# A change to a kernel

A Trainium2 kernel in raw Bass. Each change is traced through the code before it is run; then its result is given, and at the end why.

## The inputs

From the reference program:

~~~python
D_MODEL = 1024
BATCH = 1
SEQ = 512
DEPTH = 2
WINDOWS = (128, 512, 2048)
DILATIONS = (1, 4, 16)
N_GROUPS = 3
HEADS_PER_GROUP = 8
HEAD_DIM = 128
N_ATTN_HEADS = N_GROUPS * HEADS_PER_GROUP
ATTN_OUT_WIDTH = HEADS_PER_GROUP * HEAD_DIM
QKV_WIDTH = N_GROUPS * 3 * HEADS_PER_GROUP * HEAD_DIM
NUM_BUCKETS = 32
MAX_DISTANCE = 2048
LRU_WIDTH = D_MODEL
LRU_BLOCKS = 4
LRU_BLOCK_WIDTH = LRU_WIDTH // LRU_BLOCKS
LRU_CONV_WIDTH = 4
LRU_C = 8.0
D_FF = 3 * D_MODEL
FFN_CONV_WIDTH = 3
RMS_EPS = 1e-6
NEG_INF = -1e30
N_ATTN_LAYERS = (DEPTH + 1) // 2
N_LRU_LAYERS = DEPTH // 2
HEAD_DIM_2 = 64
Q_BLOCK = 128
ROPE_THETA = 10000.0
EPS = 1e-6
NSA_HEADS = 8
NSA_KV_GROUPS = 2
NSA_CMP_LEN = 32
NSA_CMP_STRIDE = 16
NSA_CMP_HIDDEN = 128
NSA_SEL_LEN = 64
NSA_SEL_TOPK = 16
NSA_WINDOW = 512
FORCE_SCORE = 1e9
NSA_WIDTH = NSA_HEADS * HEAD_DIM_2
NSA_KV_WIDTH = NSA_KV_GROUPS * HEAD_DIM_2
FOX_HEADS = 8
FOX_WIDTH = FOX_HEADS * HEAD_DIM_2
MEM_LEN = 256
MEM_HEADS = 4
N_BRANCH = 3
def setup_inputs(seed=0):
    out = dict(first_inputs(seed))
    for name, value in second_inputs(seed + 1).items():
        if name != "x":
            out[name + "_2"] = value
    return out
def setup_inputs(seed=0):
    import zlib
    import numpy as np
    out = dict(_drawn_inputs(seed))
    spreads = {}
    factors = {'lru_ga_b': 8.0,
     'lru_gx_b': 8.0,
     'mem_2': 2.729,
     'norm_g_2': 6.051,
     'mem_norm_g_2': 8.0,
     'nsa_q_norm_2': 8.0,
     'nsa_k_norm_2': 8.0,
     'cmp_pe_k_2': 8.0,
     'cmp_w1_k_2': 3.739,
     'cmp_w2_k_2': 3.663,
     'cmp_pe_v_2': 8.0,
     'fox_q_norm_2': 8.0,
     'fox_k_norm_2': 8.0,
     'mem_q_norm_2': 8.0,
     'mem_k_norm_2': 8.0}
    for name, (base, spread) in spreads.items():
        noise = np.random.default_rng([zlib.crc32(name.encode()), seed]).standard_normal(out[name].shape)
        drawn = base * np.exp(spread * noise) if base else spread * noise
        out[name] = __import__('jax').numpy.asarray(drawn.astype(out[name].dtype))
    for name, factor in factors.items():
        out[name] = (out[name] * factor).astype(out[name].dtype)
    return out
~~~

## The kernel

This version passes the check below. Parts that the changes do not touch are left out, as marked.

~~~python
from contextlib import ExitStack
import numpy as np
import concourse.bass as bass
from concourse import mybir
F32 = mybir.dt.float32
F32R = mybir.dt.float32r
BF16 = mybir.dt.bfloat16
I32 = mybir.dt.int32
ACT = mybir.ActivationFunctionType
ALU = mybir.AluOpType
AX_X = mybir.AxisListType.X
P = 128
T = 512
D = 1024
DC = D // P
TT = T // P
FC = 3 * D // P
NEG = -1.0e30
SLOTS = 3
EPS = 1e-6
# ... lines 21 to 24 left out
HD = 64
M = 256
MT = M // P
CMP_L, CMP_S = 32, 16
NC = T // CMP_S - 1
LAYER_COLS = 2 * DC + 9 + 2 * CMP_L + P + HD
C_NORM, C_MEMNORM, C_GAINS, C_PE, C_W2 = 0, DC, 2 * DC, 2 * DC + 9, 2 * DC + 9 + 2 * CMP_L
G_NSA_Q, G_CMP_K, G_SEL_K, G_WIN_K, G_FOX_Q, G_FOX_K, G_MEM_Q, G_MEM_K, G_FOX_BIAS = range(9)
# ... lines 33 to 38 stand in the diff
    def __init__(self, sem):
        self.sem, self.n, self.value, self.counted, self.engine = sem, 0, {}, False, None
    def on(self, instruction, key=None, by=1):
        instruction.then_inc(self.sem, by)
        if not self.counted:
            assert self.engine in (None, instruction.name), "events of one semaphore come from one engine"
            self.engine = instruction.name
        self.n += by
        self.value[key] = self.n
        return self.sem, self.n
    def __getitem__(self, key):
        return self.sem, self.value[key] if self.counted else 1
class Signals:
    def __init__(self, nc, ctx):
        self.every = []
        def new(name):
            self.every.append(Signal(ctx.enter_context(nc.semaphore(name))))
            return self.every[-1]
        self.unit_loaded = [new(f"unit_loaded_{s}") for s in range(SLOTS)]
        self.gains_loaded, self.ident_loaded = new("gains_loaded"), new("ident_loaded")
        self.x_loaded = [new(f"x_loaded_{k}") for k in range(DC // 2)]
        self.lru_loaded, self.taps_loaded = new("lru_cols_loaded"), new("taps_loaded")
        self.bias_loaded = [new(f"bias_loaded_{s}") for s in range(2)]
        self.consts_loaded = new("consts_loaded")
        self.w1_loaded, self.mem_loaded = new("cmp_w1_loaded"), new("mem_loaded")
        self.out_stored = new("out_stored")
        self.unit_hi, self.unit_split, self.post_added = new("unit_hi_done"), new("unit_split"), new("post_added")
        self.unit_multiplied = new("unit_multiplied")
        self.tokens_summed, self.factor_spread = new("tokens_summed"), new("factor_spread")
        self.logits_ready, self.turned = new("logits_ready"), new("turned")
        self.weighted, self.rows_turned = new("values_weighted"), new("rows_turned")
        self.rotated, self.compressed = new("rotated"), new("compressed")
        self.hi_done, self.squared = new("hi_done"), new("squared")
        self.wide_ready, self.bank_copied = new("factor_wide_ready"), new("bank_copied")
        self.exponentials, self.turned_out = new("exponentials_done"), new("turned_copied_out")
        self.rows_out, self.act_step = new("rows_copied_out"), new("function_applied")
        self.forget_biased = new("forget_biased")
        self.ones_set = new("ones_set")
        self.lo_done, self.factor_found = new("lo_done"), new("factor_found")
        self.evicted, self.residual_added = new("bank_evicted"), new("residual_added")
        self.squares_added, self.dve_step = new("squares_added"), new("vector_step_done")
        self.biased, self.maximum, self.normalized = new("logits_biased"), new("maximum_found"), new("rows_normalized")
        self.stored, self.roped = new("output_stored"), new("roped")
        self.prepared, self.gate_rows, self.short_turned_out = new("layer_prepared"), new("gate_rows_ready"), new("short_turned_copied_out")
        self.sums_read, self.gated = new("group_sums_read"), new("output_gated")
        self.widened = new("factor_widened")
class Counting:
    def __init__(self, name):
        self.name = name
    def op(self, *args, **kw):
# ... lines 89 to 95 left out
        self.nc, self.at = nc, at
    def take(self, name, shape, dt=F32):
        size = 2 if dt == BF16 else 4
        for n in shape[1:]:
            size *= n
        step = 512 if size >= 512 else 32
        self.at = -(-self.at // step) * step
        t = self.nc.alloc_sbuf_tensor_at(name, shape, dt, offset=self.at)
        self.at += -(-size // 32) * 32
        return t
class Factor:
    def __init__(self, area, name, n_tiles=TT, heads=False):
        self.by_token = area.take(f"{name}_by_token", [P, TT])
        self.wide = area.take(f"{name}_wide", [P, n_tiles * P])
# ... lines 110 to 116 stand in the diff
        self.n_tiles, self.n, self.banks, self.heads = n_tiles, n_tiles * P, banks, heads
        self.wide = r.wide[:, 0:n_tiles * P]
    def head_factor(self, heads):
        r, w = self.r, self.n_tiles * heads
        return (r.by_token if heads == 1 else r.by_head)[:, 0:w], r.by_square[heads][:, 0:w]
class Core:
    def __init__(self, nc, ctx, t):
        self.nc, self.t, self.s = nc, t, Signals(nc, ctx)
        self.bank = [ctx.enter_context(nc.psum_tensor(f"bank{b}", [P, T], F32)) for b in range(8)]
        a = Area(nc, 1152)
        self.w_raw = [a.take(f"w_raw{s}", [P, D]) for s in range(SLOTS)]
# ... lines 128 to 134 stand in the diff
        self.block_one(a.at)
        self.block_two(a.at)
        self.u = 0
    def block_one(self, at):
# ... lines 139 to 143 left out
        self.r = Factor(a, "factor")
# ... lines 145 to 150 left out
        self.v = [[a.take(f"v{s}{g}", [P, TT, P]) for g in range(GROUPS)] for s in range(2)]
# ... lines 152 to 167 left out
    def block_two(self, at):
        right = Area(self.nc, 219648)
        self.kk = right.take("consts", [P, CONST_COLS])
        self.cols = right.take("both_layers_cols", [P, 2, LAYER_COLS])
# ... lines 172 to 184 left out
        self.sel_v, self.win_v = a.take("sel_v", [P, TT, P]), a.take("win_v", [P, TT, P])
        self.mem_k, self.mem_v = a.take("mem_k", [P, 4, M]), a.take("mem_v", [P, MT, T])
        self.cmp_k = [a.take(f"cmp_k{j}", [P, NC]) for j in range(2)]
        self.at_st = [a.take(f"at_st{j}", [P, 6]) for j in range(6)]
        self.cmp_v = a.take("cmp_v", [NC, P])
        self.gate = a.take("gate_rows", [P, TT, 32])
        self.fox_base, self.fox_rhs = a.take("fox_base", [P, T], BF16), a.take("fox_rhs", [P, T], BF16)
        self.nsa_scale, self.nsa_minus = a.take("nsa_scale", [P, 8 * TT]), a.take("nsa_minus", [P, 8 * TT])
        self.mem_scale, self.mem_minus = a.take("mem_scale", [P, 4 * TT]), a.take("mem_minus", [P, 4 * TT])
        a.at = -(-a.at // 512) * 512
        late = a.at
        self.fb = a.take("fox_base_head", [P, 8, T], BF16)
        work = a.at
# ... lines 198 to 201 left out
        assert a.at == work
        self.ep_sq = [a.take(f"ep_sq{j}", [P, T]) for j in range(2)]
        self.ep_vt = [a.take(f"ep_vt{j}", [P, T]) for j in range(2)]
# ... lines 205 to 211 stand in the diff
        self.ep_wide = [Area(self.nc, a.at).take("ep_wide0", [P, T]), Area(self.nc, ropes).take("ep_wide1", [P, T])]
        self.mem_sq = [a.take(f"mem_square{j}", [P, M]) for j in range(2)]
        self.mem_r = Factor(a, "mem_factor", MT, heads=True)
# ... lines 215 to 221 stand in the diff
        self.ml, self.mh, self.mem = a.take("mem_lo", [P, DC, M], F32R), a.take("mem_hi", [P, DC, M], F32R), a.take("mem_in", [P, DC, M])
        a = Area(self.nc, 195072)
        self.z_sq = [a.take(f"z_square{j}", [P, T]) for j in range(DC)]
# ... lines 225 to 231 left out
        a = Area(self.nc, work)
        self.at_p = [a.take(f"at_p{j}", [P, T]) for j in range(3)]
        self.at_pt = [a.take(f"at_pt{j}", [P, T]) for j in range(3)]
        self.o_rows = [[a.take(f"o_rows{s}{j}", [P, TT, P]) for j in range(3)] for s in range(2)]
# ... lines 236 to 254 left out
    def memory_norm(self, layer):
        return Norm(("mem", layer), self.mem, self.cols[:, layer, C_MEMNORM:C_MEMNORM + DC], self.mh, self.ml, self.mem_sq, self.mem_r,
                    MT, banks=(4, 4), heads=True)
# ... lines 258 to 261 left out
    for layer in range(2):
# ... lines 263 to 267 left out
    for layer in range(2):
# ... lines 269 to 274 left out
def pe_unit(pe, c, key, jobs):
# ... lines 276 to 278 left out
    for out, tiles, start, stop in jobs:
        for n, (tile, rh, rl) in enumerate(tiles):
# ... lines 281 to 283 left out
            last = pe.matmul(out, lo[:, w], rh, start=False, stop=stop and n == len(tiles) - 1)
# ... lines 285 to 291 left out
def pe_together(pe, c, keys, outs, hi, lo, ready):
    first = c.u
    assert c.order[first:first + len(keys)] == keys
    for k in range(DC):
# ... lines 296 to 298 left out
        for u, out in enumerate(outs):
            if k == 0:
                pe.wait_ge(*c.s.unit_split[first + u])
# ... lines 302 to 304 left out
            last = pe.matmul(out, wl[:, w], hi[:, k, :], start=False, stop=k == DC - 1)
# ... lines 306 to 308 left out
def pe_sum_tokens(pe, c, bank, sq, n_tiles, first, last, key):
    for t in range(n_tiles):
        m = pe.matmul(bank[:, t:t + 1], sq[:, t * P:t * P + P], c.ones[:, 0:1], start=first and t == 0, stop=last, skip_group_check=True)
    c.s.tokens_summed.on(m, key)
def pe_spread(pe, c, bank, r, n_tiles, key):
    for t in range(n_tiles):
        m = pe.matmul(bank[:, t * P:t * P + P], r[:, t:t + 1].to_broadcast([P, P]), c.ident[:, :], is_transpose=True)
    c.s.factor_spread.on(m, key)
def pe_norm_sum(pe, c, z, k):
    pe.wait_ge(*c.s.squared[z.name, k])
    pe_sum_tokens(pe, c, c.bank[z.banks[0]], z.sq[k % len(z.sq)], z.n_tiles, k == 0, k == DC - 1, (z.name, k))
def pe_norm_spread(pe, c, z):
    pe.wait_ge(*c.s.factor_found[z.name])
    pe_spread(pe, c, c.bank[z.banks[1]], z.r.by_token, z.n_tiles, z.name)
# ... lines 323 to 332 left out
def pe_post_begin(pe, c, name):
    pe.wait_ge(*c.s.squares_added[name, DC - 1])
# ... lines 335 to 341 stand in the diff
        act.wait_ge(*c.s.tokens_summed[z.name, k - len(z.sq)])
    c.s.squared.on(act.activation(z.sq[k % len(z.sq)][:, 0:z.n], z.src[:, k, :], ACT.Square), (z.name, k))
def act_norm_wide(act, c, z):
    act.wait_ge(*c.s.factor_spread[z.name])
    c.s.wide_ready.on(act.activation(z.wide, c.bank[z.banks[1]][:, 0:z.n], ACT.Copy), z.name)
def dve_norm_chunk(dve, c, z, k):
# ... lines 348 to 362 stand in the diff
    d = step.on(dve.tensor_scalar(r.bitcast(I32), a.bitcast(I32), -1.0, float(0x5F3759DF), ALU.mult, ALU.add))
    for turn in range(3):
        dve.wait_ge(*d)
        d = step.on(dve.tensor_tensor(a, r, r, ALU.mult))
# ... lines 367 to 383 stand in the diff
    dve.wait_ge(*c.s.factor_found[z.name])
    c.s.dve_step.on(dve.tensor_tensor(r.by_square[1][:, 0:n], r.by_token[:, 0:n], r.by_token[:, 0:n], ALU.mult))
    d = c.s.dve_step.on(dve.tensor_copy(r.by_head[:, 0:2 * n].rearrange("p (t h) -> p t h", h=2), r.by_token[:, 0:n].unsqueeze(2).to_broadcast([P, n, 2])))
    dve.wait_ge(*d)
# ... lines 388 to 395 stand in the diff
    c.s.dve_step.on(dve.scalar_tensor_tensor(c.sq[k % 2][:, :], c.y[:, k, :], gain[:, k:k + 1], c.bank[6][:, :], ALU.mult, ALU.mult), (name, k))
def dve_post_chunk(dve, c, name, gain, k):
# ... lines 398 to 401 left out
def pool_post(pool, c, name):
    for k in range(DC):
        pool.wait_ge(*c.s.dve_step[name, k])
        c.s.post_added.on(pool.tensor_tensor(c.x[:, k, :], c.x[:, k, :], c.sq[k % 2][:, :], ALU.add), (name, k))
# ... lines 406 to 410 left out
def dve_norm_start(dve, c, z, post=None, gain=None):
    if post:
        dve_post_begin(dve, c, post, gain)
    for k in range(DC + 1):
        if post and k < DC:
            dve_post_chunk(dve, c, post, gain, k)
# ... lines 417 to 424 stand in the diff
        if n >= len(banks):
            pe.wait_ge(*c.s.bank_copied[name, n - len(banks)])
        for q in range(pieces):
            if ready and n == begun and ready(q):
                pe.wait_ge(*ready(q))
            pe_project(pe, c, keys[n * pieces + q], c.bank[banks[n % len(banks)]][:, :], hi, lo, q * DC, q == 0, q == pieces - 1)
def act_out(act, c, name, keys, banks, pieces=1):
    for n in range(DC):
        b = c.bank[banks[n % len(banks)]]
# ... lines 434 to 438 left out
def dve_out(dve, c, name):
    d = c.s.dve_step.on(dve.memset(c.acc[:, :], 0.0))
    for n in range(DC):
        dve.wait_ge(*d)
        dve.wait_ge(*c.s.squared[name, n])
        d = c.s.squares_added.on(dve.tensor_tensor(c.acc[:, :], c.acc[:, :], c.sq[n % 2][:, :], ALU.add), (name, n))
def residues(ap):
    return ap.rearrange("p (u r) -> p r u", r=DIL)
def in_order(ap, kind, g):
    return ap.rearrange("p (a b) -> p a b", a=TT) if g == 0 and kind != "q" else residues(ap)
# ... lines 449 to 468 left out
def pe_values_one(pe, c, a, r):
# ... lines 470 to 474 left out
    rows = [c.v[s][0][:, j, :] for j in range(TT)] + [c.v[s][1][:, r, :], c.v[s][2][:, r, :]]
# ... lines 476 to 536 left out
def act_attention_one(act, c, z):
    for h in range(HEADS):
# ... lines 539 to 542 left out
        for j in range(9):
            if h == 0 and j == 0:
                act_norm_start(act, c, z, lambda k: c.s.x_loaded[k // 2]["all"])
            if h == HEADS - 1 and j == 0:
                act.wait_ge(*c.s.prepared["decay"])
# ... lines 548 to 595 left out
def dve_attention_one(dve, c, z):
    scale = float(P) ** -0.5
# ... lines 598 to 600 left out
        for j, (kind, g) in enumerate(KINDS):
# ... lines 602 to 635 left out
    c.s.act_step.on(act.activation(e, e, ACT.Exp, scale=-1.0), name)
def dve_log_sigmoid(dve, c, out, v, w, name, key):
    e, z2, p = w
    step = c.s.dve_step
# ... lines 640 to 687 left out
def act_ffn(act, c, layer, z, post):
    act_norm_start(act, c, z, lambda k: c.s.post_added[post, k])
    for n in range(FC):
# ... lines 691 to 699 left out
        act.wait_ge(*c.s.dve_step["gated", layer, n])
# ... lines 701 to 707 left out
def dve_ffn(dve, c, layer, z, post, post_gain):
# ... lines 709 to 725 left out
        c.s.dve_step.on(dve.tensor_tensor(c.cv[s][:, :], c.cg[s][:, :], c.cv[s][:, :], ALU.mult), ("gated", layer, n))
        dve.wait_ge(*c.s.hi_done["hid", layer, n])
        c.s.lo_done.on(dve.tensor_tensor(c.hid_lo[:, n, :], c.cv[s][:, :], c.hid_hi[:, n, :].bitcast(F32), ALU.subtract), ("hid", layer, n))
    if layer == 1:
        dve.wait_ge(*c.s.consts_loaded["cols", 1])
# ... lines 731 to 733 left out
def pe_lru(pe, c, z, post):
# ... lines 735 to 739 left out
    for b in range(4):
        banks = [c.bank[4 * ((b + 1) % 2) + q] for q in range(4)]
# ... lines 742 to 759 left out
def act_lru(act, c, z, post):
# ... lines 761 to 768 left out
    cols = c.lru[:, 0:64].rearrange("p (n k) -> p k n", k=8)
    for b in range(4):
        banks = [c.bank[4 * ((b + 1) % 2) + q] for q in range(4)]
# ... lines 772 to 791 left out
    for ch in range(DC):
        act.wait_ge(*c.s.dve_step["gated", ch])
# ... lines 794 to 803 left out
    step = c.s.dve_step
# ... lines 805 to 843 left out
        step.on(dve.tensor_tensor(c.xb[:, ch, :], c.xb[:, ch, :], c.th[:, ch, :], ALU.mult), ("gated", ch))
# ... lines 845 to 848 left out
    def __init__(self, m, kind, dst, gain=None, heads=2, memory=False):
        self.m, self.kind, self.dst, self.gain, self.heads, self.memory = m, kind, dst, gain, heads, memory
        self.n = M if memory else T
        self.tiles = self.n // P
        self.turn, self.group, self.at = 0, None, None
class Group:
    def __init__(self, c, which, every, col):
        self.of = [every[m] for m in which]
        self.heads, self.tiles, self.memory = self.of[0].heads, self.of[0].tiles, self.of[0].memory
        self.w, self.last, self.col = self.heads * self.tiles, which[-1], col
        self.cols = self.w * len(which)
        self.r = c.group_r[col // 64][:, 0:self.cols]
        for i, s in enumerate(self.of):
            s.group, s.at = self, i * self.w
def slots(c):
    out = [("key", c.kc[0][:, :]), ("value", c.kc[1][:, :]), ("gates", None)]
    out += [("k", c.sel_k[0][:, :], G_SEL_K), ("k", c.win_k[0][:, :], G_WIN_K)]
    out += [("q", c.nsa_q[:, n, :], G_NSA_Q) for n in range(4)]
    out += [("rows", c.sel_v[:, :, :]), ("rows", c.win_v[:, :, :])]
    for n in range(4):
        for m in (2 * n, 2 * n + 1):
            if m < 4:
                out.append(("k", c.mem_k[:, m, :], G_MEM_K, 1, True))
            else:
                out.append(("rows", c.mem_v[:, :, (m - 4) * P:(m - 3) * P], None, 2, True))
# ... lines 874 to 876 left out
    out += [("rows", c.fox_v[:, :, n * P:(n + 1) * P]) for n in range(4)]
    out = [Slot(m, *s) for m, s in enumerate(out)]
    for i, s in enumerate([s for s in out if s.kind in ("q", "k")]):
        s.turn = i
    for i, s in enumerate([s for s in out if s.kind == "rows"]):
        s.turn = i
    groups = [Group(c, which, out, 64 * i) for i, which in
# ... lines 884 to 890 stand in the diff
    if s and s.kind in ("q", "k"):
        yield "sums", s
    if m in groups:
        yield "factors", groups[m]
    if m in SPREAD:
        yield "spread", every[SPREAD[m]]
    if m in ROPE:
# ... lines 898 to 905 stand in the diff
def pe_free(pe, c, b):
    if c.free[b]:
        pe.wait_ge(*c.free[b])
def pe_projections(pe, c, layer):
    z, zm = c.layer_norm(layer), c.memory_norm(layer)
    every, groups = slots(c)
    compressed, memory = pe_compressed(pe, c, layer), pe_memory(pe, c, zm)
    c.free = {b: None for b in range(8)}
    pe_norm_start(pe, c, z, [("z", layer, m) for m in range(3)])
    for m in range(SLOTS_TWO + 1):
        if m < SLOTS_TWO:
            s = every[m]
# ... lines 918 to 922 left out
                hi, lo = (zm.hi, zm.lo) if s.memory else (z.hi, z.lo)
                pe_project(pe, c, ("z", layer, m), c.bank[m % 4][:, 0:s.n], hi, lo)
# ... lines 925 to 931 stand in the diff
def pe_later(pe, c, layer, what, s):
    if what == "sums":
        pe.wait_ge(*c.s.squared["ep", layer, s.m])
        pe_free(pe, c, 7)
        rhs = c.kk[:, K_HALF:K_HALF + 2] if s.heads == 2 else c.ones[:, 0:1]
        for t in range(s.tiles):
            col = s.group.col + s.at + t * s.heads
            m = pe.matmul(c.bank[7][:, col:col + s.heads], c.ep_sq[s.turn % 2][:, t * P:t * P + P], rhs, start=t == 0, stop=True, skip_group_check=True)
        c.s.tokens_summed.on(m, ("ep", layer, s.m))
    elif what == "factors":
        c.free[7] = c.s.sums_read[layer, s.last]
    elif what == "spread":
        pe.wait_ge(*(c.s.widened[layer, s.m] if s.heads == 2 else c.s.factor_found["ep", layer, s.group.last]))
        pe_free(pe, c, 6)
        for t in range(s.tiles):
            r = c.ep_wide[s.m % 2][:, t * P:t * P + P] if s.heads == 2 else s.group.r[:, s.at + t:s.at + t + 1].to_broadcast([P, P])
            m = pe.matmul(c.bank[6][:, t * P:t * P + P], r, c.ident[:, :], is_transpose=True)
        c.s.factor_spread.on(m, ("ep", layer, s.m))
        c.free[6] = c.s.stored["ep", layer, s.m]
    elif what == "rope":
        pe.wait_ge(*(c.s.stored["ep", layer, s.m] if s.kind == "k" else c.s.bank_copied["z", layer, s.m] if s.kind == "q" else c.s.evicted["z", layer, s.m]))
        pe_free(pe, c, 5)
        c.s.rotated.on(pe.matmul(c.bank[5][:, :], c.kk[:, K_ROT:K_ROT + P], s.dst, start=True, stop=True), (layer, s.m))
        c.free[5] = c.s.dve_step["rot", layer, s.m]
    elif what == "turn":
        pe.wait_ge(*c.s.evicted["z", layer, s.m])
        pe_free(pe, c, 4)
        for t in range(s.tiles):
            m = pe.matmul(c.bank[4][:, t * P:t * P + P], c.ep_vt[s.turn % 2][:, t * P:t * P + P], c.ident[:, :], is_transpose=True)
        c.s.rows_turned.on(m, (layer, s.m))
        c.free[4] = c.s.rows_out[layer, s.m]
    elif what == "gates":
        pe.wait_ge(*c.s.act_step["gates", layer])
        pe_free(pe, c, 4)
        for t in range(TT):
            m = pe.matmul(c.bank[4][:, t * 32:t * 32 + 32], c.gs[0:32, t * P:t * P + P], c.ident[0:32, 0:32], is_transpose=True)
        c.s.rows_turned.on(m, (layer, s.m))
        c.free[4] = c.s.gate_rows[layer]
def act_projections(act, c, layer):
    z, zm = c.layer_norm(layer), c.memory_norm(layer)
    every, groups = slots(c)
# ... lines 973 to 979 left out
    for m in range(SLOTS_TWO + 1):
        for what, s in later(every, groups, m):
            if what == "turn":
                act.wait_ge(*c.s.rows_turned[layer, s.m])
# ... lines 984 to 990 stand in the diff
        if m == 9:
            act.wait_ge(*c.s.forget_biased[layer])
            act_log_sigmoid(act, c, c.fw[0][F_ROW:P, :], c.fr[F_ROW:P, :], ("forget", layer))
        if m < SLOTS_TWO:
            act_epilogue(act, c, layer, every[m], every)
def act_widen(act, c, layer, s):
    act.wait_ge(*c.s.factor_found["ep", layer, s.group.last])
    if s.m >= 25:
        act.wait_ge(*c.s.factor_spread["ep", layer, s.m - 2])
    r = s.group.r[:, s.at:s.at + s.group.w]
    c.s.widened.on(act.activation(c.ep_wide[s.m % 2][:, :].rearrange("p (h d) -> p h d", d=HD), r.unsqueeze(2).to_broadcast([P, 2 * s.tiles, HD]), ACT.Copy), (layer, s.m))
def act_epilogue(act, c, layer, s, every):
    bank = c.bank[s.m % 4]
    if s.kind in ("q", "k"):
        act.wait_ge(*c.s.unit_multiplied["z", layer, s.m])
        gain = c.cols[:, layer, C_GAINS + s.gain:C_GAINS + s.gain + 1]
        c.s.bank_copied.on(act.activation(s.dst, bank[:, 0:s.n], ACT.Copy, scale=gain), ("z", layer, s.m))
        if s.turn >= 2:
            act.wait_ge(*c.s.tokens_summed["ep", layer, two_turns_back(every, s).m])
        c.s.squared.on(act.activation(c.ep_sq[s.turn % 2][:, 0:s.n], bank[:, 0:s.n], ACT.Square), ("ep", layer, s.m))
    elif s.kind == "gates":
        act.wait_ge(*c.s.evicted["z", layer, s.m])
        c.s.act_step.on(act.activation(c.gs[0:32, :], c.gs[0:32, :], ACT.Tanh, scale=0.5), ("gates", layer))
        bias = c.cols[F_ROW:P, layer, C_GAINS + G_FOX_BIAS:C_GAINS + G_FOX_BIAS + 1]
        c.s.forget_biased.on(act.activation(c.fr[F_ROW:P, :], c.fr[F_ROW:P, :], ACT.Identity, bias=bias), layer)
def dve_projections(dve, c, layer):
    z, zm = c.layer_norm(layer), c.memory_norm(layer)
    every, groups = slots(c)
    compressed, memory, forget = dve_compressed(dve, c, layer), dve_memory(dve, c, layer, zm), dve_forget(dve, c, layer)
    if layer == 0:
# ... lines 1021 to 1036 stand in the diff
        if m >= 9:
            next(forget, None)
            next(forget, None)
        if m < SLOTS_TWO:
            dve_epilogue(dve, c, layer, every[m], every, zm if every[m].memory else z)
# ... lines 1042 to 1049 left out
def dve_epilogue(dve, c, layer, s, every, z):
    bank = c.bank[s.m % 4]
    if s.kind in ("q", "k"):
        return
    dve.wait_ge(*c.s.unit_multiplied["z", layer, s.m])
    if s.kind == "rows":
        if s.turn >= 2:
            dve.wait_ge(*c.s.rows_turned[layer, two_turns_back(every, s).m])
        last = dve.tensor_tensor(c.ep_vt[s.turn % 2][:, 0:s.n], bank[:, 0:s.n], z.wide, ALU.mult)
    elif s.kind == "gates":
        dve.tensor_tensor(c.gs[0:32, :], bank[0:32, :], z.wide[0:32, :], ALU.mult)
        last = dve.tensor_tensor(c.fr[F_ROW:P, :], bank[F_ROW:P, :], z.wide[F_ROW:P, :], ALU.mult)
    else:
        last = dve.tensor_tensor(s.dst, bank[:, :], z.wide, ALU.mult)
    c.s.evicted.on(last, ("z", layer, s.m))
def dve_later(dve, c, layer, what, s, z):
    if what == "factors":
        dve_group_factors(dve, c, layer, s, z)
    elif what == "spread":
        dve.wait_ge(*c.s.factor_spread["ep", layer, s.m])
        dve.wait_ge(*c.s.bank_copied["z", layer, s.m])
        c.s.stored.on(dve.tensor_tensor(s.dst, s.dst, c.bank[6][:, 0:s.n], ALU.mult), ("ep", layer, s.m))
    elif what == "rope":
# ... lines 1073 to 1078 left out
        if s.kind == "k":
            first, second = (c.sel_k, c.win_k)[s.m - 3]
            dve.memset(second[0:HD, :], 0.0)
            dve.memset(first[HD:P, :], 0.0)
            dve.tensor_tensor(second[HD:P, :], c.ep_rope[0][HD:P, :], c.ep_rope[1][HD:P, :], ALU.add)
            c.s.roped.on(dve.tensor_tensor(first[0:HD, :], c.ep_rope[0][0:HD, :], c.ep_rope[1][0:HD, :], ALU.add), (layer, s.m))
        else:
            c.s.roped.on(dve.tensor_tensor(s.dst, c.ep_rope[0][:, :], c.ep_rope[1][:, :], ALU.add), (layer, s.m))
    elif what == "gates":
        dve.wait_ge(*c.s.rows_turned[layer, s.m])
        c.s.gate_rows.on(dve.tensor_scalar(c.gate[:, :, :], c.bank[4][:, 0:TT * 32].rearrange("p (t n) -> p t n", n=32), 0.5, 0.5, ALU.mult, ALU.add), layer)
def dve_group_factors(dve, c, layer, g, z):
    step, count = c.s.dve_step, len(g.of)
    dve.wait_ge(*c.s.tokens_summed["ep", layer, g.last])
    dve.wait_ge(*c.s.prepared[z.name])
# ... lines 1094 to 1100 stand in the diff
    dve.wait_ge(*d)
    d = step.on(dve.tensor_scalar(a.bitcast(I32), m.bitcast(I32), 1, None, ALU.logical_shift_right))
    dve.wait_ge(*d)
    d = step.on(dve.tensor_scalar(r.bitcast(I32), a.bitcast(I32), -1.0, float(0x5F3759DF), ALU.mult, ALU.add))
    for _ in range(3):
        dve.wait_ge(*d)
        d = step.on(dve.tensor_tensor(a, r, r, ALU.mult))
        dve.wait_ge(*d)
        d = step.on(dve.scalar_tensor_tensor(a, a, -0.5, m, ALU.mult, ALU.mult))
# ... lines 1110 to 1124 stand in the diff
    for k in range(1, DC):
        if k == 1:
            pe_free(pe, c, 4)
# ... lines 1128 to 1133 left out
    c.free[4] = c.s.wide_ready[z.name]
def act_memory(act, c, z):
    _, layer = z.name
# ... lines 1137 to 1158 left out
def pe_compress(pe, c, layer, which):
    yield
    b = c.bank[5]
    pe.wait_ge(*c.s.prepared["xw", layer, which])
# ... lines 1163 to 1168 left out
def pe_compressed(pe, c, layer):
    cb, w2 = c.bank[5], c.cols[:, layer, C_W2:C_W2 + P + HD]
    yield from pe_compress(pe, c, layer, 0)
    pe.wait_ge(*c.s.dve_step["cmp", layer, 0])
    c.s.compressed.on(pe.matmul(cb[:, 0:2 * NC], w2[:, 0:P], c.hid[:, :], start=True, stop=True), (layer, "keys"))
    c.free[5] = c.s.squared["cmp", layer]
    yield
    pe.wait_ge(*c.s.squared["cmp", layer])
    pe_free(pe, c, 7)
    c.s.tokens_summed.on(pe.matmul(c.bank[7][0:NC, T - 2:T], c.cmp_sq[:, :], c.kk[:, K_HALF:K_HALF + 2], start=True, stop=True, skip_group_check=True), ("cmp", layer))
    c.free[7] = c.s.factor_found["cmp", layer]
    yield
    pe.wait_ge(*c.s.prepared["cmp_wide", layer])
    pe_free(pe, c, 6)
    c.s.factor_spread.on(pe.matmul(c.bank[6][:, 0:NC], c.cmp_wide[:, :], c.ident[0:NC, 0:NC], is_transpose=True), ("cmp", layer))
    c.free[6] = c.s.stored["cmp", layer]
    yield from pe_compress(pe, c, layer, 1)
    pe.wait_ge(*c.s.dve_step["cmp", layer, 1])
# ... lines 1187 to 1189 left out
    c.free[5] = c.s.bank_copied["cmp", layer]
def act_compress(act, c, layer, which):
# ... lines 1192 to 1195 left out
    if which:
        act.wait_ge(*c.s.dve_step["cmp", layer, 0])
# ... lines 1198 to 1200 left out
def act_compressed(act, c, layer):
# ... lines 1202 to 1206 left out
    for g in range(2):
        rows = slice(g * HD, (g + 1) * HD)
# ... lines 1209 to 1215 left out
    c.s.bank_copied.on(act.activation(c.cmp_v[:, :], cb[0:NC, 0:P], ACT.Copy), ("cmp", layer))
def dve_compress(dve, c, layer, which):
# ... lines 1218 to 1224 left out
    for g in range(2):
        rows = slice(g * HD, (g + 1) * HD)
        for half in range(2):
            x = c.kc[which][rows, half * CMP_S:half * CMP_S + NC * CMP_S].rearrange("p (n l) -> p l n", l=CMP_S)
            e = c.cols[rows, layer, pe_col + half * CMP_S:pe_col + (half + 1) * CMP_S].unsqueeze(2).to_broadcast([HD, CMP_S, NC])
            m = dve.tensor_tensor(c.xw[rows, half * CMP_S:(half + 1) * CMP_S, g * NC:(g + 1) * NC], x, e, ALU.add)
    c.s.prepared.on(m, ("xw", layer, which))
    yield
    yield
    dve.wait_ge(*c.s.act_step["cmp", layer, which])
    c.s.dve_step.on(dve.scalar_tensor_tensor(c.hid[:, :], c.hid_tanh[:, :], 1.0, c.hid[:, :], ALU.add, ALU.mult), ("cmp", layer, which))
def dve_compressed(dve, c, layer):
# ... lines 1237 to 1246 stand in the diff
    gain = c.cols[:, layer, C_GAINS + G_CMP_K:C_GAINS + G_CMP_K + 1]
    for g in range(2):
        rows = slice(g * HD, (g + 1) * HD)
        dve.memset(c.cmp_k[1 - g][rows, :], 0.0)
        d = dve.scalar_tensor_tensor(c.cmp_k[g][rows, :], c.cmp_raw[rows, :], gain[rows, :], c.bank[6][rows, 0:NC], ALU.mult, ALU.mult)
    c.s.stored.on(d, ("cmp", layer))
    yield from dve_compress(dve, c, layer, 1)
def dve_forget(dve, c, layer):
    k, w, parts, step = c.kk, c.fw, c.parts, c.s.dve_step
# ... lines 1256 to 1263 left out
    d = step.on(dve.tensor_tensor_scan(rest[lo, :], w[0][lo, :], raw[lo, :], 0.0, ALU.mult, ALU.add))
# ... lines 1265 to 1294 left out
        self.layer, self.n, self.i, self.j, self.kind = layer, n, i, j, kind
# ... lines 1296 to 1298 left out
        self.rows, self.tiles = min(self.keys, P), (self.keys + P - 1) // P
# ... lines 1300 to 1328 left out
def pe_attend(pe, c, layer):
    z, tasks = c.layer_norm(layer), tasks_of(layer)
    pe.wait_ge(*c.s.roped[layer, 8])
    pe.wait_ge(*c.s.stored["cmp", layer])
# ... lines 1333 to 1339 left out
        n, step = divmod(now, CHUNK)
# ... lines 1341 to 1345 left out
        if n and step in BACK:
# ... lines 1347 to 1352 left out
def pe_back(pe, c, layer, n, j, b):
    pe.wait_ge(*c.s.stored["rows", layer, n, j])
# ... lines 1355 to 1358 left out
    c.free[b] = c.s.gated["back", layer, n, j]
def pe_logits(pe, c, t):
    b, q, i, j, last = c.bank[t.index % 3], t.q, t.i, t.j, slice(t.i * P, (t.i + 1) * P)
# ... lines 1362 to 1368 left out
    elif t.kind == "fox":
        pe.wait_ge(*c.s.stored["ep", t.layer, 24 + 2 * t.n])
# ... lines 1371 to 1388 left out
    c.free[u] = c.s.turned_out[t.t]
def pe_output(pe, c, t):
    u = 5 + t.index % 2
    o, pt, values = c.bank[u][:, 0:t.width], c.at_pt[t.index % 3], values_of(c, t)
    if t.index == 0:
        pe.wait_ge(*c.s.bank_copied["cmp", t.layer])
# ... lines 1395 to 1401 left out
    c.free[u] = c.s.stored[t.t]
def act_attend(act, c, layer):
    tasks = tasks_of(layer)
    for now in range(STEPS):
# ... lines 1406 to 1411 left out
        if now < TASKS:
# ... lines 1413 to 1417 left out
            c.s.exponentials.on(act.activation(c.at_p[t.index % 3][:, 0:t.keys], c.bank[t.index % 3][:, 0:t.keys], ACT.Exp,
                                               scale=exp_scale(c, t), bias=st[:, 1:2], accum_out=st[:, 2:3]), t.t)
        n, step = divmod(now, CHUNK)
# ... lines 1421 to 1424 left out
        if n and step in BACK_HI:
            j = BACK_HI[step]
            act.wait_ge(*c.s.gated["back", layer, n - 1, j])
            c.s.hi_done.on(act.activation(c.o_hi[j][:, n - 1, :], c.o_all[:, n - 1 + 4 * j, :], ACT.Copy), ("back", layer, n - 1, j))
def act_stage(act, c, layer, n, tasks):
    if n:
        act.wait_ge(*c.s.logits_ready[tasks[CHUNK * n - 3].t])
    else:
        act.wait_ge(*c.s.prepared["fox_blank", layer])
    act.wait_ge(*c.s.stored["ep", layer, 23 + 2 * n])
# ... lines 1435 to 1444 left out
def exp_scale(c, t):
    if t.kind == "fox":
        return HD ** -0.5
    col = t.n * TT + t.i if t.kind == "mem" else (t.n * TT + t.i) * 2 + t.j
    return (c.mem_scale if t.kind == "mem" else c.nsa_scale)[:, col:col + 1]
def minus_scale(c, t):
    if t.kind == "fox":
        return -HD ** -0.5
    col = t.n * TT + t.i if t.kind == "mem" else (t.n * TT + t.i) * 2 + t.j
    return (c.mem_minus if t.kind == "mem" else c.nsa_minus)[:, col:col + 1]
def dve_attend(dve, c, layer):
    z, step, tasks = c.layer_norm(layer), c.s.dve_step, tasks_of(layer)
    dve.wait_ge(*step["nsa_scale", layer])
    dve.wait_ge(*step["mem_scale", layer])
    dve.memset(c.fq[0][HD:P, :], 0.0)
    c.s.prepared.on(dve.memset(c.fq[1][0:HD, :], 0.0), ("fox_blank", layer))
    for now in range(STEPS):
# ... lines 1462 to 1481 left out
        if 0 <= now - 1 < TASKS:
# ... lines 1483 to 1485 left out
            if a.which is not None:
                dve.wait_ge(*d)
                col = 3 * a.n + 12 * a.j + a.which
                step.on(dve.tensor_scalar(sa[:, 5:6], sa[:, 4:5], c.gate[:, a.i, col:col + 1], None, ALU.mult), ("factor", a.t))
# ... lines 1490 to 1513 left out
def dve_store(dve, c, t):
    st, o = c.at_st[t.index % 6], c.bank[5 + t.index % 2][:, 0:t.width]
    kind = {"fox": 1, "mem": 2}.get(t.kind, 0)
    out = c.o_rows[t.n % 2][kind][:, t.i, t.j * HD:t.j * HD + t.width]
    factor = st[:, 4:5] if t.which is None else st[:, 5:6]
    dve.wait_ge(*c.s.weighted[t.t])
    dve.wait_ge(*c.s.dve_step["factor", t.t])
    if t.n >= 2 and t.kind in ("cmp", "fox", "mem"):
        dve.wait_ge(*c.s.rows_turned["back", t.layer, t.n - 2, kind])
    if t.kind in ("sel", "win"):
# ... lines 1524 to 1532 left out
    c.free[j] = c.s.evicted["merge", layer, i, j]
W_OUT_BANKS = (4, 5, 2, 3)
def pe_merge(pe, c, layer):
    z = c.layer_norm(layer)
    for i in range(4):
# ... lines 1538 to 1540 left out
        for br in range(3):
            banks = [(6 + 2 * br + e) % 8 for e in range(2)]
# ... lines 1543 to 1583 left out
def dve_merge(dve, c, layer):
    z, g, step = c.layer_norm(layer), [b[:, :] for b in c.g], c.s.dve_step
    for i in range(4):
        for j in range(6):
            dve.wait_ge(*c.s.unit_multiplied["merge", layer, i, j])
            if i:
                dve.wait_ge(*(c.s.lo_done["merge", layer, i - 1, j // 3] if j % 3 == 0 else step["add", layer, i - 1, j]))
# ... lines 1591 to 1599 left out
                    d = step.on(dve.tensor_tensor(g[3 * e], g[3 * e], g[j], ALU.add), ("add", layer, i, j))
# ... lines 1601 to 1612 left out
def pe_program(pe, c):
# ... lines 1614 to 1622 left out
    pe.wait_ge(*c.s.prepared["masks"])
    for layer in range(2):
# ... lines 1625 to 1627 left out
def act_program(act, c):
# ... lines 1629 to 1642 left out
    act.wait_ge(*c.s.consts_loaded["cols", 1])
    for layer in range(2):
# ... lines 1645 to 1657 left out
    for layer in range(2):
# ... lines 1659 to 1661 left out
def pool_program(pool, c):
    begins = {("up", 0, 0, 0): "attn_out", ("lru_in", 0): ("down", 0), ("up", 1, 0, 0): "lru_out", ("z", 0, 0): ("down", 1)}
    post = {c.order.index(key) + SLOTS - 1: name for key, name in begins.items()}
    for u in range(len(c.order)):
# ... lines 1666 to 1671 left out
        for quarter in range(4):
            w = slice(quarter * D // 4, (quarter + 1) * D // 4)
            last = pool.tensor_tensor(c.w_lo[s][:, w], c.w_raw[s][:, w], c.w_hi[s][:, w].bitcast(F32), ALU.subtract)
# ... lines 1675 to 1699 left out
def _bias_rows(rel_bias):
    u = np.arange(P)
    out = np.empty((HEADS, P, DIL * T + 2 * P), np.float32)
    def put(lo, m, valid, dil, g):
        rows = rel_bias[_bucket(np.clip(m, 0, P) * dil)]
# ... lines 1705 to 1721 left out
def _layout_one(i):
# ... lines 1723 to 1732 left out
    gates = np.stack([f["lru_ga_w"][0], f["lru_gx_w"][0]])
    gates = gates.reshape(2, 4, 2, P, 2, P).transpose(1, 3, 0, 4, 2, 5).reshape(4, P, D)
# ... lines 1735 to 1740 left out
    for layer in range(2):
# ... lines 1742 to 1751 left out
def _layout_two(i):
# ... lines 1753 to 1755 left out
    parts, cols, w1 = [], [], []
    for layer in range(2):
# ... lines 1758 to 1768 left out
        both = [np.concatenate([merge[:, 2 * n], merge[:, 2 * n + 1], br[n]]) for n in range(4)]
# ... lines 1770 to 1776 left out
        one = [two(f["nsa_q_norm"][layer]), *[two(f["nsa_k_norm"][layer][j]) for j in range(3)], two(f["fox_q_norm"][layer]),
               two(f["fox_k_norm"][layer]), f["mem_q_norm"][layer], f["mem_k_norm"][layer], fb]
# ... lines 1779 to 1811 left out
    one, a = _layout_one(inputs)
# ... lines 1813 to 1825 left out
~~~

## The check

Each version is built for the chip and then run in the instruction-level simulator with its race detector on. The run must end, and the outputs must be finite and agree with the reference within bounds. A version can fail by a data race, a semaphore race, a deadlock, NaN or inf, wrong values, a read of memory that it has not written, or a refusal by the build. The simulator fills memory that was never written with NaN and refuses most reads of bytes that still belong to an earlier tile.

## Change 1, to the kernel above

~~~diff
--- before.py
+++ after.py
@@ -33,6 +33,7 @@
 K_COS, K_SIN, K_ROT, K_MASK, K_CMASK, K_HALF, K_SEL, K_PART = 0, T, 2 * T, 2 * T + P, 2 * T + 2 * P, 2 * T + 3 * P, 2 * T + 3 * P + 2, 2 * T + 3 * P + 10
 CONST_COLS = K_PART + 3
 F_ROW = 64
+WORK, GROUP_WORK = 16, 320
 FREE = 195072 - 2048
 N_COLS = 8 * 8
 class Signal:
@@ -110,7 +111,6 @@
         if heads:
             self.by_head = area.take(f"{name}_by_head", [P, 2 * TT])
             self.by_square = {h: area.take(f"{name}_square{h}", [P, h * TT]) for h in (1, 2)}
-        self.tmp = [area.take(f"{name}_tmp{j}", [P, TT]) for j in range(2)]
 class Norm:
     def __init__(self, name, src, gain, hi, lo, sq, r, n_tiles=TT, banks=(7, 6), heads=False):
         self.name, self.src, self.gain, self.hi, self.lo, self.sq, self.r = name, src, gain, hi, lo, sq, r
@@ -128,7 +128,7 @@
         self.w_hi = [a.take(f"w_hi{s}", [P, D], F32R) for s in range(SLOTS)]
         self.w_lo = [a.take(f"w_lo{s}", [P, D], F32R) for s in range(SLOTS)]
         self.x = a.take("x_res", [P, DC, T])
-        self.narrow = [a.take(f"narrow{j}", [P, 8]) for j in range(3)]
+        self.narrow = a.take("narrow", [P, 8])
         self.ident, self.ones = a.take("ident", [P, P]), a.take("ones", [P, P])
         self.gains = a.take("gains", [P, N_COLS])
         self.lru, self.taps = a.take("lru_cols", [P, 72]), a.take("taps", [P, 16 * FC])
@@ -205,7 +205,6 @@
         ropes = a.at
         self.ep_rope = [a.take(f"ep_rope{j}", [P, T]) for j in range(2)]
         self.group_r = [a.take(f"group_r{j}", [P, 64]) for j in range(5)]
-        self.group_m, self.group_a = a.take("group_m", [P, 64]), a.take("group_a", [P, 64])
         self.hid_tanh = a.take("cmp_hidden_tanh", [P, 2 * NC])
         self.fw += [a.take(f"forget_work{j}", [P, T]) for j in (1, 2)]
         a.at = -(-a.at // 512) * 512
@@ -215,7 +214,7 @@
         self.hid = a.take("cmp_hidden", [P, 2 * NC])
         self.parts = [a.take(f"fox_part{j}", [P, T], BF16) for j in range(3)]
         self.cmp_raw, self.cmp_sq = a.take("cmp_raw", [P, NC]), a.take("cmp_squares", [P, NC])
-        self.cmp_nar = [a.take(f"cmp_nar{j}", [NC, 2]) for j in range(3)]
+        self.cmp_nar = a.take("cmp_nar", [NC, 2])
         self.cmp_wide = a.take("cmp_wide", [NC, P])
         assert a.at <= 195072, a.at
         a = Area(self.nc, 195072)
@@ -335,7 +334,7 @@
     pe.wait_ge(*c.s.bank_copied[name, DC - 1])
     pe_sum_tokens(pe, c, c.bank[7], c.acc, TT, True, True, ("post", name))
     pe.wait_ge(*c.s.factor_found["post", name])
-    pe_spread(pe, c, c.bank[6], c.narrow[0], TT, ("post", name))
+    pe_spread(pe, c, c.bank[6], c.narrow, TT, ("post", name))
 def act_norm_chunk(act, c, z, k):
     c.s.hi_done.on(act.activation(z.hi[:, k, :], z.src[:, k, :], ACT.Copy, scale=z.gain[:, k:k + 1]), (z.name, k))
     if k >= len(z.sq):
@@ -348,15 +347,10 @@
     dve.wait_ge(*c.s.hi_done[z.name, k])
     c.s.lo_done.on(dve.scalar_tensor_tensor(z.lo[:, k, :], z.src[:, k, :], z.gain[:, k:k + 1], z.hi[:, k, :].bitcast(F32),
                                             ALU.mult, ALU.subtract), (z.name, k))
-def dve_rsqrt(dve, c, r, ss, tmp, scale, factor=None):
-    m, a = tmp
+def dve_rsqrt(dve, c, out, ss, work, scale):
+    m, a, r = work
     step = c.s.dve_step
-    if factor is None:
-        d = step.on(dve.tensor_scalar(m, ss, scale, EPS, ALU.mult, ALU.add))
-    else:
-        d = step.on(dve.scalar_tensor_tensor(m, ss, scale, factor[1], ALU.mult, ALU.mult))
-        dve.wait_ge(*d)
-        d = step.on(dve.tensor_scalar(m, m, EPS, None, ALU.add))
+    d = step.on(dve.tensor_scalar(m, ss, scale, EPS, ALU.mult, ALU.add))
     dve.wait_ge(*d)
     d = step.on(dve.tensor_scalar(a.bitcast(I32), m.bitcast(I32), 1, None, ALU.logical_shift_right))
     dve.wait_ge(*d)
@@ -367,17 +361,17 @@
         dve.wait_ge(*d)
         d = step.on(dve.scalar_tensor_tensor(a, a, -0.5, m, ALU.mult, ALU.mult))
         dve.wait_ge(*d)
-        last = dve.scalar_tensor_tensor(r, a, 1.5, r, ALU.add, ALU.mult)
-        if turn < 2 or factor is not None:
+        last = dve.scalar_tensor_tensor(r if turn < 2 else out, a, 1.5, r, ALU.add, ALU.mult)
+        if turn < 2:
             d = step.on(last)
-    if factor is not None:
-        dve.wait_ge(*d)
-        last = dve.tensor_tensor(r, r, factor[0], ALU.mult)
     return last
+def bank_columns(bank, first, n, rows=P):
+    return [bank[0:rows, first + j * n:first + (j + 1) * n] for j in range(3)]
 def dve_norm_factor(dve, c, z):
     dve.wait_ge(*c.s.tokens_summed[z.name, DC - 1])
     n, r = z.n_tiles, z.r
-    found = dve_rsqrt(dve, c, r.by_token[:, 0:n], c.bank[z.banks[0]][:, 0:n], [a[:, 0:n] for a in r.tmp], 1.0 / D)
+    b = c.bank[z.banks[0]]
+    found = dve_rsqrt(dve, c, r.by_token[:, 0:n], b[:, 0:n], bank_columns(b, WORK, n), 1.0 / D)
     c.s.factor_found.on(found, z.name)
 def dve_norm_heads(dve, c, z):
     n, r = z.n_tiles, z.r
@@ -388,8 +382,8 @@
     c.s.prepared.on(dve.tensor_tensor(r.by_square[2][:, 0:2 * n], r.by_head[:, 0:2 * n], r.by_head[:, 0:2 * n], ALU.mult), z.name)
 def dve_post_begin(dve, c, name, gain):
     dve.wait_ge(*c.s.tokens_summed["post", name])
-    r, m, a = [b[:, 0:TT] for b in c.narrow]
-    c.s.factor_found.on(dve_rsqrt(dve, c, r, c.bank[7][:, 0:TT], (m, a), 1.0 / D), ("post", name))
+    b = c.bank[7]
+    c.s.factor_found.on(dve_rsqrt(dve, c, c.narrow[:, 0:TT], b[:, 0:TT], bank_columns(b, WORK, TT), 1.0 / D), ("post", name))
     dve.wait_ge(*c.s.factor_spread["post", name])
     dve_post_scale(dve, c, name, gain, 0)
 def dve_post_scale(dve, c, name, gain, k):
@@ -417,8 +411,6 @@
         if k >= 1:
             dve_norm_chunk(dve, c, z, k - 1)
     dve_norm_factor(dve, c, z)
-    if z.heads:
-        dve_norm_heads(dve, c, z)
     dve.wait_ge(*c.s.wide_ready[z.name])
 def pe_out(pe, c, name, keys, hi, lo, banks, pieces=1, ready=None, begun=0):
     for n in range(begun, DC):
@@ -884,7 +876,7 @@
               enumerate(([3, 4, 5, 6, 7, 8], [11, 12, 14, 15], [13, 16, 19, 22], [23, 24, 25, 26], [27, 28, 29, 30]))]
     return out, {g.last + 1: g for g in groups}
 SPREAD = {10: 3, 11: 4, 17: 11, 18: 12, 19: 14, 20: 15, 28: 23, 29: 24, 30: 25, 31: 26, 32: 27, 33: 28, 34: 29, 35: 30}
-ROPE = {1: 0, 11: 3, 12: 4, 13: 5, 14: 6, 15: 7, 16: 8}
+ROPE = {3: 0, 12: 3, 13: 4, 23: 5, 24: 6, 25: 7, 26: 8}
 SLOTS_TWO = 35
 def later(every, groups, m):
     s = every[m - 1] if 1 <= m <= SLOTS_TWO else None
@@ -898,8 +890,8 @@
         yield "rope", every[ROPE[m]]
     if s and s.kind == "rows":
         yield "turn", s
-    if s and s.kind == "gates":
-        yield "gates", s
+    if m == 4:
+        yield "gates", every[2]
 def two_turns_back(every, s):
     kinds = ("rows",) if s.kind == "rows" else ("q", "k")
     return [x for x in every if x.kind in kinds and x.turn == s.turn - 2][0]
@@ -925,7 +917,7 @@
             c.free[m % 4] = c.s.squared["ep", layer, m] if s.kind in ("q", "k") else c.s.evicted["z", layer, m]
         for what, s in later(every, groups, m):
             pe_later(pe, c, layer, what, s)
-        if m >= 3:
+        if m >= 4:
             next(compressed, None)
             next(memory, None)
             next(memory, None)
@@ -984,7 +976,7 @@
                 c.s.rows_out.on(act.activation(s.dst, c.bank[4][:, 0:s.n].rearrange("p (t n) -> p t n", n=P), ACT.Copy), (layer, s.m))
             if what == "spread" and s.heads == 2:
                 act_widen(act, c, layer, s)
-        if m >= 3:
+        if m >= 4:
             next(compressed, None)
             next(memory, None)
             next(memory, None)
@@ -1021,16 +1013,17 @@
         dve_norm_start(dve, c, z, ("down", 1), c.gain(3, 1))
     else:
         dve_norm_factor(dve, c, z)
-        dve_norm_heads(dve, c, z)
         dve.wait_ge(*c.s.wide_ready[z.name])
     for m in range(SLOTS_TWO + 1):
         for what, s in later(every, groups, m):
             dve_later(dve, c, layer, what, s, zm if s.memory else z)
+        if m == 3:
+            dve_norm_heads(dve, c, z)
         if m == 2:
             c.s.dve_step.on(dve.memset(c.xw[:, :, :], 0.0), ("blank", layer))
         if m == 8:
             dve_forget_blank(dve, c)
-        if m >= 3:
+        if m >= 4:
             next(compressed, None)
             next(memory, None)
             next(memory, None)
@@ -1094,7 +1087,7 @@
     def split(ap):
         return ap.rearrange("p (s w) -> p s w", w=g.w)
     f, f2 = (a.unsqueeze(1).to_broadcast([P, count, g.w]) for a in z.head_factor(g.heads))
-    m, a, r = c.group_m[:, 0:g.cols], c.group_a[:, 0:g.cols], g.r
+    m, a, r = bank_columns(c.bank[7], GROUP_WORK, g.cols)
     d = c.s.sums_read.on(dve.scalar_tensor_tensor(split(m), split(c.bank[7][:, g.col:g.col + g.cols]), g.heads / P, f2, ALU.mult, ALU.mult), (layer, g.last))
     dve.wait_ge(*d)
     d = step.on(dve.tensor_scalar(m, m, EPS, None, ALU.add))
@@ -1110,15 +1103,11 @@
         dve.wait_ge(*d)
         d = step.on(dve.scalar_tensor_tensor(r, a, 1.5, r, ALU.add, ALU.mult))
     dve.wait_ge(*d)
-    d = c.s.factor_found.on(dve.tensor_tensor(split(r), split(r), f, ALU.mult), ("ep", layer, g.last))
-    if g.last == 8:
-        dve.wait_ge(*d)
-        dve.tensor_scalar(c.nsa_scale[:, :], r[:, 2 * g.w:], HD ** -0.5, None, ALU.mult)
-        step.on(dve.tensor_scalar(c.nsa_minus[:, :], r[:, 2 * g.w:], -HD ** -0.5, None, ALU.mult), ("nsa_scale", layer))
-    if g.last == 22:
-        dve.wait_ge(*d)
-        dve.tensor_scalar(c.mem_scale[:, :], r, P ** -0.5, None, ALU.mult)
-        step.on(dve.tensor_scalar(c.mem_minus[:, :], r, -P ** -0.5, None, ALU.mult), ("mem_scale", layer))
+    c.s.factor_found.on(dve.tensor_tensor(split(g.r), split(r), f, ALU.mult), ("ep", layer, g.last))
+    if g.last in (8, 22):
+        name, scale, minus, first, by = {8: ("nsa_scale", c.nsa_scale, c.nsa_minus, 2, HD ** -0.5), 22: ("mem_scale", c.mem_scale, c.mem_minus, 0, P ** -0.5)}[g.last]
+        dve.scalar_tensor_tensor(split(scale[:, :]), split(r)[:, first:, :], by, f[:, first:, :], ALU.mult, ALU.mult)
+        step.on(dve.scalar_tensor_tensor(split(minus[:, :]), split(r)[:, first:, :], -by, f[:, first:, :], ALU.mult, ALU.mult), (name, layer))
 def pe_memory(pe, c, z):
     yield
     yield
@@ -1237,10 +1226,9 @@
     yield from dve_compress(dve, c, layer, 0)
     yield
     dve.wait_ge(*c.s.tokens_summed["cmp", layer])
-    nar = [a[:, :] for a in c.cmp_nar]
-    d = c.s.factor_found.on(dve_rsqrt(dve, c, nar[0], c.bank[7][0:NC, T - 2:T], nar[1:], 1.0 / HD), ("cmp", layer))
-    dve.wait_ge(*d)
-    c.s.prepared.on(dve.tensor_copy(c.cmp_wide[:, :].rearrange("p (h d) -> p h d", d=HD), nar[0].unsqueeze(2).to_broadcast([NC, 2, HD])), ("cmp_wide", layer))
+    d = c.s.factor_found.on(dve_rsqrt(dve, c, c.cmp_nar[:, :], c.bank[7][0:NC, T - 2:T], bank_columns(c.bank[7], T - 8, 2, NC), 1.0 / HD), ("cmp", layer))
+    dve.wait_ge(*d)
+    c.s.prepared.on(dve.tensor_copy(c.cmp_wide[:, :].rearrange("p (h d) -> p h d", d=HD), c.cmp_nar[:, :].unsqueeze(2).to_broadcast([NC, 2, HD])), ("cmp_wide", layer))
     yield
     dve.wait_ge(*c.s.factor_spread["cmp", layer])
     dve.wait_ge(*c.s.squared["cmp", layer])
~~~

### Trace

1. Hunks in order.
   - WORK=16 and GROUP_WORK=320 are added, and `Factor.tmp` goes.
   - `narrow`, `cmp_nar` shrink to one tile; `group_m`, `group_a` go.
   - `pe_spread` takes `c.narrow`.
   - `dve_rsqrt` takes three work views and a separate `out`; `bank_columns` cuts them from a PSUM bank.
   - `dve_norm_factor` and `dve_post_begin` use the sum bank from column 16.
   - `dve_norm_heads` leaves `dve_norm_start` and the layer-0/1 branches and moves to m == 3.
   - ROPE steps move, gates move to m == 4, and the generators start at m >= 4 on PE, ACT and DVE.
   - `dve_group_factors` works in bank 7 from column 320 and makes the nsa/mem scales from PSUM `r`.
   - `dve_compressed` works in bank 7 from column T-8.

2. Column ranges.
   - Norm, n=4: columns 16–27. Memory norm, n=2, bank 4: 16–21. Sums lie at 0–3, so they are clear.
   - Groups: slots 3–8 have w = 2*4 = 8, so cols = 48 and work is 320–463. Sums end at 256+32 = 288.
   - cmp: 504–509, with sums at 510–511. No byte overlap exists and bank width 512 is kept. Every work element is fp32 or int32, so the 4-byte PSUM write rule holds.

3. Is each work column written before it is read? `m` is written by the first tensor_scalar or scalar_tensor_tensor, `a` by the shift, `r` by the magic subtraction, each followed by `dve.wait_ge(*d)`. The last turn writes `out`, and `step.on` is skipped because the caller attaches `factor_found`. The unwaited `last` is followed only by the caller's signal, so the chain closes.

4. New operand kinds. `dve.tensor_tensor(a, r, r, ALU.mult)` now has both inputs in PSUM, and `scalar_tensor_tensor(a, a, -0.5, m, ...)` and `scalar_tensor_tensor(r, a, 1.5, r, ...)` too. The Trainium skill's PSUM page says a VectorE instruction may take at most one tensor input from PSUM, and that a second one is read as zeros without an error. On the chip the first turn gives a = 0, then a = 0, then r = 1.5*0. That is a hardware-level fault on every schedule. Whether the builder refuses it or the simulator models it is not shown by any printed line, so this stays an open risk of a refusal or of wrong values.

5. Moved steps. ROPE 3:0 runs on PE and DVE from one `later`, before the generators at m = 4, so the key rope precedes `dve_compress`. Gates at m = 4 wait `act_step["gates"]`, which ACT issues in its epilogue at m = 2, so there is no cycle. q ropes at 23–26 wait `bank_copied`, long since given, and `pe_attend` waits `roped[layer, 8]`.

6. Could the moved ropes collide with `ep_wide1`, which lies at `ropes`, the bytes of `ep_rope0`? Slot 3 widens at m = 10 and slot 23 at m = 28. ACT's widen of 23 waits `factor_found["ep", layer, 26]`, which DVE signals at m = 27, after the rope at 26. Rope of slot 3 at m = 12 waits for the rotation, which PE gives only after `stored` of slot 3, itself after the spread has read `ep_wide1`. Closed.

7. Is `prepared[z.name]` given before use? `dve_norm_heads` at m = 3 precedes the first group at m = 9. For zm the call inside `dve_memory` lies in lines left out; nothing printed shows a loss.

8. Shapes of the scales. Group 8: f has [P, 6, 8], `first` = 2 leaves 4x8 = 32 = 8*TT. Group 22: w = 4, count 4, 16 = 4*TT. They match. Multiplying `r` by f reproduces the former use of finished `r`.

9. Bank 7 between PE and DVE. The Trainium skill's PSUM page says a TensorE write and a VectorE access to one bank and quadrant at once collide even in disjoint columns. Which waits keep PE out while DVE works?
   - Norm and post: PE's spread waits `factor_found`, after all bank work. Closed.
   - cmp: `c.free[7] = c.s.factor_found["cmp", layer]`, so the next sums wait for the end. Closed.
   - Groups: `c.free[7] = c.s.sums_read[layer, s.last]`, and `sums_read` is raised by the first instruction, before about a dozen accesses to `m`, `a`, `r`. Before the change those lay in SBUF; now they lie in bank 7.

10. Group 8 (DVE at m = 9). The next sums are slot 11 at m = 12. PE at m = 10 spreads slot 3, waiting `widened`, which waits `factor_found`. The same step turns slot 9, waiting `evicted` of slot 9, which DVE issues after the nsa scales. Ordered.

11. Group 15 (DVE at m = 16). PE at m = 17 projects slot 17 into bank 1, freed by `squared` of slot 13. `later` then yields "sums" for slot 16 before "spread" of slot 11. The sums wait `squared["ep", layer, 16]` from ACT and `sums_read[layer, 15]` only. ACT's epilogue of slot 16 waits on PE's `unit_multiplied` and an earlier `tokens_summed`, not on DVE's step 16. The first wait for `factor_found` of 15 is in that later spread. So PE's matmul writes of bank 7 columns 128+ have no order against DVE's Newton turns in columns 320+.

12. Group 22 (m = 23). Slot 23 sums at m = 24 wait `squared` of 23 and `sums_read[layer, 22]`. Bank 0 for slot 24 was freed by `evicted` of slot 20. Rope of slot 5 at m = 23 waits `bank_copied` of 5 and an old `free[5]`. Nothing waits for this group's finish, and the `mem_scale` instructions read `r` in bank 7 later still. Unordered as well.

13. Group 26 (m = 27). Slot 27 sums at m = 28 come before the spread of 23 in the same step; again only `sums_read` holds them. A long projection may separate the two in time, but no semaphore does.

14. Weighing. Three unordered same-bank pairs between PE writes and DVE accesses follow from `free[7]` being released at `sums_read`. The two-PSUM-input operands are certain on every schedule for the chip, but whether the builder or simulator acts on them is not printed. The forecast is a PSUM bank conflict on bank 7, first at slot 16's sums against group 15's factors, with an operand refusal or wrong values as the alternatives.

Verdict before the run: it fails with a data race (chance of passing: 27 in 100).

### Result

The version was refused by the build.

~~~text
AssertionError: tensor_tensor: in0 and in1 cannot both be in PSUM; an instruction reads at most one non-scalar input from PSUM (copy one to SBUF first)
  line 596, in dve_attention_one: dve_norm_start(dve, c, z)
  line 413, in dve_norm_start: dve_norm_factor(dve, c, z)
  line 374, in dve_norm_factor: found = dve_rsqrt(dve, c, r.by_token[:, 0:n], b[:, 0:n], bank_columns(b, WORK, n), 1.0 / D)
  line 360, in dve_rsqrt: d = step.on(dve.tensor_tensor(a, r, r, ALU.mult))
~~~

## Why change 1 failed

Another version passed the same check. Against the failing version:

~~~diff
--- before.py
+++ after.py
@@ -81,7 +81,7 @@
         self.biased, self.maximum, self.normalized = new("logits_biased"), new("maximum_found"), new("rows_normalized")
         self.stored, self.roped = new("output_stored"), new("roped")
         self.prepared, self.gate_rows, self.short_turned_out = new("layer_prepared"), new("gate_rows_ready"), new("short_turned_copied_out")
-        self.sums_read, self.gated = new("group_sums_read"), new("output_gated")
+        self.gated = new("output_gated")
         self.widened = new("factor_widened")
 class Counting:
     def __init__(self, name):
@@ -205,6 +205,7 @@
         ropes = a.at
         self.ep_rope = [a.take(f"ep_rope{j}", [P, T]) for j in range(2)]
         self.group_r = [a.take(f"group_r{j}", [P, 64]) for j in range(5)]
+        self.group_root = a.take("group_root", [P, 64])
         self.hid_tanh = a.take("cmp_hidden_tanh", [P, 2 * NC])
         self.fw += [a.take(f"forget_work{j}", [P, T]) for j in (1, 2)]
         a.at = -(-a.at // 512) * 512
@@ -347,8 +348,8 @@
     dve.wait_ge(*c.s.hi_done[z.name, k])
     c.s.lo_done.on(dve.scalar_tensor_tensor(z.lo[:, k, :], z.src[:, k, :], z.gain[:, k:k + 1], z.hi[:, k, :].bitcast(F32),
                                             ALU.mult, ALU.subtract), (z.name, k))
-def dve_rsqrt(dve, c, out, ss, work, scale):
-    m, a, r = work
+def dve_rsqrt(dve, c, r, ss, work, scale):
+    m, a = work
     step = c.s.dve_step
     d = step.on(dve.tensor_scalar(m, ss, scale, EPS, ALU.mult, ALU.add))
     dve.wait_ge(*d)
@@ -357,16 +358,16 @@
     d = step.on(dve.tensor_scalar(r.bitcast(I32), a.bitcast(I32), -1.0, float(0x5F3759DF), ALU.mult, ALU.add))
     for turn in range(3):
         dve.wait_ge(*d)
-        d = step.on(dve.tensor_tensor(a, r, r, ALU.mult))
+        d = step.on(dve.tensor_tensor(a, m, r, ALU.mult))
         dve.wait_ge(*d)
-        d = step.on(dve.scalar_tensor_tensor(a, a, -0.5, m, ALU.mult, ALU.mult))
+        d = step.on(dve.scalar_tensor_tensor(a, a, -0.5, r, ALU.mult, ALU.mult))
         dve.wait_ge(*d)
-        last = dve.scalar_tensor_tensor(r if turn < 2 else out, a, 1.5, r, ALU.add, ALU.mult)
+        last = dve.scalar_tensor_tensor(r, a, 1.5, r, ALU.add, ALU.mult)
         if turn < 2:
             d = step.on(last)
     return last
 def bank_columns(bank, first, n, rows=P):
-    return [bank[0:rows, first + j * n:first + (j + 1) * n] for j in range(3)]
+    return [bank[0:rows, first + j * n:first + (j + 1) * n] for j in range(2)]
 def dve_norm_factor(dve, c, z):
     dve.wait_ge(*c.s.tokens_summed[z.name, DC - 1])
     n, r = z.n_tiles, z.r
@@ -931,7 +932,7 @@
             m = pe.matmul(c.bank[7][:, col:col + s.heads], c.ep_sq[s.turn % 2][:, t * P:t * P + P], rhs, start=t == 0, stop=True, skip_group_check=True)
         c.s.tokens_summed.on(m, ("ep", layer, s.m))
     elif what == "factors":
-        c.free[7] = c.s.sums_read[layer, s.last]
+        c.free[7] = c.s.factor_found["ep", layer, s.last]
     elif what == "spread":
         pe.wait_ge(*(c.s.widened[layer, s.m] if s.heads == 2 else c.s.factor_found["ep", layer, s.group.last]))
         pe_free(pe, c, 6)
@@ -1087,8 +1088,8 @@
     def split(ap):
         return ap.rearrange("p (s w) -> p s w", w=g.w)
     f, f2 = (a.unsqueeze(1).to_broadcast([P, count, g.w]) for a in z.head_factor(g.heads))
-    m, a, r = bank_columns(c.bank[7], GROUP_WORK, g.cols)
-    d = c.s.sums_read.on(dve.scalar_tensor_tensor(split(m), split(c.bank[7][:, g.col:g.col + g.cols]), g.heads / P, f2, ALU.mult, ALU.mult), (layer, g.last))
+    (m, a), r = bank_columns(c.bank[7], GROUP_WORK, g.cols), c.group_root[:, 0:g.cols]
+    d = step.on(dve.scalar_tensor_tensor(split(m), split(c.bank[7][:, g.col:g.col + g.cols]), g.heads / P, f2, ALU.mult, ALU.mult))
     dve.wait_ge(*d)
     d = step.on(dve.tensor_scalar(m, m, EPS, None, ALU.add))
     dve.wait_ge(*d)
@@ -1097,9 +1098,9 @@
     d = step.on(dve.tensor_scalar(r.bitcast(I32), a.bitcast(I32), -1.0, float(0x5F3759DF), ALU.mult, ALU.add))
     for _ in range(3):
         dve.wait_ge(*d)
-        d = step.on(dve.tensor_tensor(a, r, r, ALU.mult))
+        d = step.on(dve.tensor_tensor(a, m, r, ALU.mult))
         dve.wait_ge(*d)
-        d = step.on(dve.scalar_tensor_tensor(a, a, -0.5, m, ALU.mult, ALU.mult))
+        d = step.on(dve.scalar_tensor_tensor(a, a, -0.5, r, ALU.mult, ALU.mult))
         dve.wait_ge(*d)
         d = step.on(dve.scalar_tensor_tensor(r, a, 1.5, r, ALU.add, ALU.mult))
     dve.wait_ge(*d)
~~~

The change makes `bank_columns` return three views of a PSUM bank and unpacks them in `dve_rsqrt` as `m, a, r = work`. The line `tensor_tensor(a, r, r, ALU.mult)` is unchanged. Before, `m` and `a` came from `Factor.tmp` and `r` was `r.by_token`, all in SBUF. Now both inputs are the same slice of bank 7, columns 24 to 27 for n = 4.

The deciding rule is printed in the message: "an instruction reads at most one non-scalar input from PSUM". The Trainium skill's PSUM page states the same limit for VectorE. The message's path runs through the first norm, `dve_attention_one` to `dve_norm_factor`, at the first turn. The two `scalar_tensor_tensor` lines of the turn, and the same three lines in `dve_group_factors`, pair PSUM inputs likewise; the build stopped before reporting them (not run).

The repair cures this. `bank_columns` gives two views, `r` returns to SBUF (the caller's output tile, or `group_root`), and the product is regrouped as `tensor_tensor(a, m, r, ...)` then `scalar_tensor_tensor(a, a, -0.5, r, ...)`. Each instruction now has at most one PSUM input, and the value is still -0.5·m·r² before the 1.5 is added.

On a chip. The build refuses this version, so no program exists and nothing reaches a chip.

The trace in hindsight. Step 4 found the cause: it quoted `tensor_tensor(a, r, r, ALU.mult)` and the one-PSUM-input limit. Step 14 went wrong. It called the pair certain on every schedule, then ranked it beneath the unordered accesses of steps 11 to 13. It left open that the builder might let an illegal operand through, although the check lists a refusal by the build among the ways to fail; the message shows that the build refuses this operand. A refusal while building also precedes any race report, and `r, r` is visibly one bank slice.

The second fault, steps 11 to 13, rests on `c.free[7] = c.s.sums_read[layer, s.last]`, raised by the group's first instruction. It was not run. The passing version does not have it: `sums_read` is gone, `c.free[7]` takes `factor_found`, and the scale instructions after that signal read `group_root` in SBUF.

Step 10 does not place the matmul that `pe_compressed` makes in bank 7; the printed yields do not show whether it comes before or after group 8's factors.

To carry over. When scratch tiles of a VectorE chain move from SBUF to PSUM, list the memory of every tensor input of every instruction in the chain, squares of one tile included; two in PSUM are refused by the build, before any ordering fault can be reported.
